# A change to a kernel

A Trainium2 kernel in raw Bass. Each change is traced through the code before it is run; then its result is given, and at the end why.

## The inputs

From the reference program:

~~~python
D_MODEL = 1024
BATCH = 1
SEQ = 256
DEPTH = 2
N_HEADS = 16
HEAD_DIM = 64
N_KV_HEADS = 4
ROT_DIM = HEAD_DIM // 4
ROPE_THETA = 500000.0
MOBA_BLOCK = 256
MOBA_TOPK = 3
MOBA_QCHUNK = 32
WINDOW = 128
D_FF = 2816
CONV_W = 3
N_A = DEPTH // 2
N_B = DEPTH - N_A
EPS = 1e-6
NEG = -1e30
DEPTH_2 = 1
N_MIXERS = 4
CHUNK = 64
CONV_K = 5
PLE_DIM = 256
GDN_QK_HEADS = 8
GDN_V_HEADS = 16
GDN_HEAD_DIM = 128
GDN_KEY_WIDTH = GDN_QK_HEADS * GDN_HEAD_DIM
GDN_VAL_WIDTH = GDN_V_HEADS * GDN_HEAD_DIM
GDN_CONV_CH = 2 * GDN_KEY_WIDTH + GDN_VAL_WIDTH
GDN_IN = GDN_CONV_CH + GDN_VAL_WIDTH + 4 * GDN_V_HEADS
M2_D_INNER = 2 * D_MODEL
M2_HEAD_DIM = 64
M2_HEADS = M2_D_INNER // M2_HEAD_DIM
M2_GROUPS = 4
M2_HEADS_PER_GROUP = M2_HEADS // M2_GROUPS
M2_STATE = 128
M2_CONV_CH = M2_D_INNER + 2 * M2_GROUPS * M2_STATE
M2_IN = M2_D_INNER + M2_CONV_CH + 2 * M2_HEADS
HG_EXPAND = 128
HG_HEADS = D_MODEL // HG_EXPAND
HG_WIDTH = HG_HEADS * HG_EXPAND
HG_IN = 5 * HG_WIDTH
GLA_HEADS = 4
def setup_inputs(seed=0):
    out = dict(first_inputs(seed))
    for name, value in second_inputs(seed + 1).items():
        if name != "x":
            out[name + "_2"] = value
    return out
def setup_inputs(seed=0):
    import zlib
    import numpy as np
    out = dict(_drawn_inputs(seed))
    spreads = {}
    factors = {'attn_norm': 8.0,
     'kv_norm': 7.343,
     'sinks_b': 33.605,
     'ffn_norm': 3.127,
     'conv_b': 5.176,
     'gdn_norm_w_2': 16.321,
     'moe_b_group_2': 64.0,
     'moe_b_router_2': 21.67}
    for name, (base, spread) in spreads.items():
        noise = np.random.default_rng([zlib.crc32(name.encode()), seed]).standard_normal(out[name].shape)
        drawn = base * np.exp(spread * noise) if base else spread * noise
        out[name] = jnp.asarray(drawn.astype(out[name].dtype))
    for name, factor in factors.items():
        out[name] = (out[name] * factor).astype(out[name].dtype)
    return out
~~~

## The kernel

This version passes the check below. Parts that the changes do not touch are left out, as marked.

~~~python
from contextlib import ExitStack
import numpy as np
import concourse.bass as bass
from concourse import mybir
F32 = mybir.dt.float32
BF16 = mybir.dt.bfloat16
I32 = mybir.dt.int32
ALU = mybir.AluOpType
ACT = mybir.ActivationFunctionType
AX = mybir.AxisListType
P = 128
T = 256
# ... lines 13 to 19 left out
GH = 8
# ... lines 21 to 95 left out
def build(nc, a, consts, comb_dram, out):
    ctx = ExitStack()
    with ctx:
# ... lines 99 to 191 left out
        ktok = sb("ktok", [P, 2, TT, P])
# ... lines 193 to 235 left out
        acc = ctx.enter_context(nc.psum_tensor("acc", [P, 4, 512], F32))
# ... lines 237 to 314 left out
        gd = Stage("gdn", GH, 4, 1, {})
        gd.fronts = sem("gdn_projected")
        (gd.gates_in, gd.gates_added, gd.gates_exp, gd.gates_set, gd.gates_summed, gd.gates_ready) = (
            sem(f"gdn_gates_{n}") for n in ("projected", "added", "exp", "set", "summed", "ready"))
        gd.qk, gd.v, gd.z = sem("gdn_qk_projected"), sem("gdn_v_projected"), gd.fronts
        (gd.first, gd.taps, gd.tanh, gd.silu, gd.ztanh, gd.zsilu, gd.zready, gd.sq) = (
            sem(f"gdn_{n}") for n in ("first_tap", "taps", "tanh", "silu", "z_tanh", "z_silu", "z_ready", "squared"))
        (gd.ss, gd.vt, gd.row, gd.qkr, gd.kq, gd.vtok, gd.gu, gd.lgr, gd.expo, gd.decay) = (
            sem(f"gdn_{n}") for n in ("norms_summed", "v_transposed", "rows_summed", "norms_ready", "kq_ready",
                                      "vtok_ready", "gU_ready", "LG_ready", "exponent_ready", "decay_ready"))
        (gd.kk, gd.kt, gd.ktok, gd.db, gd.n1, gd.am, gd.y2, gd.x2t, gd.x2) = (
# ... lines 326 to 328 left out
        (gd.g, gd.gev, gd.xg, gd.xev, gd.yg, gd.yev) = (
            sem(f"gdn_{n}") for n in ("level_row", "level_row_ready", "level_product", "level_inverse_ready",
                                      "level_product_T", "level_inverse_T_ready"))
        (gd.r1, gd.vn1, gd.vdec, gd.s, gd.sev, gd.ks, gd.rb, gd.qse, gd.r2, gd.vn2, gd.o, gd.osum, gd.orms,
# ... lines 333 to 549 left out
        def _(pe):
# ... lines 551 to 710 left out
            def delta_rule():
# ... lines 712 to 743 left out
                                            w[:, k, tile % 2 * P:(tile % 2 + 1) * P], hT[:, k, :],
                                            start=k == 0, stop=k == KT - 1)
                        else:
                            t = tile - 4
                            ins = pe.matmul(wb[:, 2, t * T:(t + 1) * T], hT[:, k, t * P:(t + 1) * P],
                                            w_z(s)[:, k, :], start=k == 0, stop=k == KT - 1)
                    if q in (3, 7, 11):
                        ins.then_inc({3: gd.qk, 7: gd.v, 11: gd.z}[q], 1)
                def norms_and_sums(i):
                    pe.wait_ge(gd.sq, i + 1)
                    pe.matmul(wb[:, 3, :], ones, sq[:].rearrange("p a b -> p (a b)"), start=True, stop=True)\
                        .then_inc(gd.ss, 1)
                    pe.wait_ge(gd.silu, 4 * (i + 1))
                    for d in range(2):
                        pe.wait_ge(gd.gu, 2 * i + d + 1)
                        pe.matmul(wb[:, d, :], ones, gU[:, d].rearrange("p t v c -> p (t v c)"),
                                  start=True, stop=True).then_inc(gd.row, 1)
                def turn_values(i):
                    pe.wait_ge(gd.zsilu, i + 1)
                    for t, v in problems():
                        ins = pe.transpose(col(wb[:, 2, :], t, v), cq[:, 2 + v, t * P:(t + 1) * P], ident)
                    ins.then_inc(gd.vt, 1)
                def products(i, s):
                    pe.wait_ge(gd.kq, 2 * (i + 1))
                    for t in range(TT):
                        ins = pe.matmul(wb[:, 3, t * T:(t + 1) * T], kq[s][:, t, 0, :],
                                        kq[s][:, t].rearrange("p a b -> p (a b)"), start=True, stop=True)
                    ins.then_inc(gd.kk, 1)
                    pe.wait_ge(gd.vtok, i + 1)
                    for t in range(TT):
                        ins = pe.transpose(wb[:, 2, t * P:(t + 1) * P], kq[s][:, t, 0, :], ident)
                    ins.then_inc(gd.kt, 1)
                def first_inverse(i):
                    for d in range(2):
                        pe.wait_ge(gd.y2, 2 * i + d + 1)
                        for t, v in problems():
                            ins = pe.transpose(col(acc[:, 2 + d, :], t, v), YI[:, d, t, v, :], ident)
                        ins.then_inc(gd.x2t, 1)
                early = 5
                def turn_output(i):
                    pe.wait_ge(gd.on, i + 1)
                    for v in range(2):
                        for t in range(TT):
                            ins = pe.transpose(wb[:, 2, (2 * v + t) * P:(2 * v + t + 1) * P], og[:, t, v, :], ident)
                    ins.then_inc(gd.ot, 1)
                def body(i, s, more):
                    chunks = list(range(early, 12)) if more else []
                    further = not isinstance(i, int) or i < GH - 2
                    def fill(n):
                        for _ in range(n):
                            if chunks:
                                proj(i + 1, 1 - s, chunks.pop(0))
                    first_chunks = list(range(early)) if further else []
                    def fill_early(n):
                        for _ in range(n):
                            if first_chunks:
                                proj(i + 2, s, first_chunks.pop(0))
                    for n in range(len(LEVELS)):
                        for d in range(2):
                            if n == 0:
                                pe.wait_ge(gd.x2, 2 * i + d + 1)
                                if d == 0:
                                    pe.wait_ge(gd.ktok, i + 1)
                                    pe.wait_ge(gd.vtok, i + 1)
                            else:
                                pe.wait_ge(gd.xev, 10 * i + 2 * (n - 1) + d + 1)
                                pe.wait_ge(gd.yev, 12 * i + 2 * (n - 1) + d + 1)
                            for t, v in problems():
                                ins = pe.matmul(col(acc[:, d, :], t, v), AM[:, d, t, v, :], XI[:, d, t, v, :],
                                                start=True, stop=True)
                            ins.then_inc(gd.g, 1)
                        fill(1)
                        for d in range(2):
                            pe.wait_ge(gd.gev, 12 * i + 2 * n + d + 1)
                            if n < len(LEVELS) - 1:
                                for t, v in problems():
                                    ins = pe.matmul(col(acc[:, 2 + d, :], t, v), YI[:, d, t, v, :],
                                                    GI[:, d, t, v, :], start=True, stop=True)
                                ins.then_inc(gd.xg, 1)
                            for t, v in problems():
# ... lines 824 to 830 stand in the diff
                    if more:
                        norms_and_sums(i + 1)
                    pe.wait_ge(gd.yev, 12 * (i + 1))
                    for t, v in problems():
                        ins = pe.matmul(col(acc[:, 0, :], t, v), YI[:, t, t, v, :], vtok[s][:, t, v, :],
                                        start=True, stop=True)
                    ins.then_inc(gd.r1, 1)
                    if more:
                        turn_values(i + 1)
                    pe.wait_ge(gd.vdec, i + 1)
                    for t in range(TT):
                        ins = pe.matmul(acc[:, 1, t * T:(t + 1) * T], ktok[:, s, t, :],
                                        vdec[:, t].rearrange("p v c -> p (v c)"), start=True, stop=True)
                    ins.then_inc(gd.s, 1)
                    pe.wait_ge(gd.sev, i + 1)
                    for which in range(2):
                        for t in range(TT):
                            ins = pe.matmul(acc[:, 2 + which, t * T:(t + 1) * T], kq[s][:, t, which, :],
                                            Sst[:, 1 - t].rearrange("p v c -> p (v c)"), start=True, stop=True)
                        ins.then_inc(gd.ks, 1)
                    if more:
                        products(i + 1, 1 - s)
                        pe.wait_ge(gd.expo, 2 * (i + 2))
                    fill_early(1)
                    pe.wait_ge(gd.rb, i + 1)
                    for t, v in problems():
                        ins = pe.matmul(col(acc[:, 0, :], t, v), YI[:, 1 - t, t, v, :], rb[:, t, v, :],
                                        start=True, stop=True)
                    ins.then_inc(gd.r2, 1)
                    fill_early(1)
                    pe.wait_ge(gd.vn2, i + 1)
                    for t, v in problems():
                        pe.matmul(col(acc[:, 1, :], t, v), QA[:, t, t, v, :], vn1[:, t, v, :],
                                  start=True, stop=False)
                        ins = pe.matmul(col(acc[:, 1, :], t, v), QA[:, 1 - t, t, v, :], vn2[:, t, v, :],
                                        start=False, stop=True)
                    ins.then_inc(gd.o, 1)
# ... lines 868 to 875 stand in the diff
                norms_and_sums(0)
                turn_values(0)
                products(0, 0)
                first_inverse(0)
                for q in range(early):
                    proj(1, 1, q)
                in_pairs(pe, GH, body)
                pe.wait_ge(gd.OT, GH)
                pe.wait_ge(gd.osum, 2 * GH)
                for f in range(GV):
                    if f == GV - 2:
                        turn_output(GH - 1)
                        pe.wait_ge(gd.OT, GH + 1)
                    if f % 8 == 0:
                        pe.wait_ge(s_wout[f // 8], 16)
                    for t in range(TT):
                        for n in range(2):
                            ins = pe.matmul(all_acc[2 * t + n], OT[:, f, t * P:(t + 1) * P],
                                            w_out(f // 8)[:, f % 8, n * 512:(n + 1) * 512],
                                            start=f == 0, stop=f == GV - 1)
                        if f == GV - 1 and t == 0:
                            ins.then_inc(s_acc, 1)
                    if f % 8 == 7:
                        ins.then_inc(s_mixed, 1)
            def experts():
                hT_plain(1)
                for t in range(TT):
                    for k in range(KT):
                        ins = pe.matmul(acc[:, 0, t * 36:(t + 1) * 36], hT[:, k, t * P:(t + 1) * P], wr[:, k, :],
                                        start=k == 0, stop=k == KT - 1)
                ins.then_inc(rt_pe, 1)
            def route():
                pe.wait_ge(rt_dve, RT_COMB)
                for t in range(TT):
                    ins = pe.transpose(acc[0:EXPERTS, 1, t * P:(t + 1) * P],
                                       comb[:, t].rearrange("p g e -> p (g e)"), ident)
                pe.wait_ge(rt_dve, RT_CHOSEN)
                for t in range(TT):
                    for tile in range(t + 1):
                        pe.matmul(acc[:, 2, t * EXPERTS:(t + 1) * EXPERTS], const("le") if tile == t else ones,
                                  chosen[:, tile, :], start=tile == 0, stop=tile == t)
                for tile in range(TT):
                    ins = pe.matmul(acc[:, 2, TT * EXPERTS:(TT + 1) * EXPERTS], ones, chosen[:, tile, :],
                                    start=tile == 0, stop=tile == TT - 1)
                ins.then_inc(rt_pe, 1)
                pe.wait_ge(rt_dve, RT_PLACES)
                for t in range(TT):
                    ins = pe.transpose(acc[0:EXPERTS, 1, T + t * P:T + (t + 1) * P], place[:, t, :], ident)
                ins.then_inc(rt_pe, 1)
                pe.wait_ge(s_combT, 1)
                pe.wait_ge(s_most, 1)
            def routed():
                def gather(j, half):
                    for k in range(4 * half, 4 * half + 4):
                        for t in range(TT):
                            ins = pe.matmul(wb[:, half, (k % 4) * P:(k % 4 + 1) * P],
                                            xres[:, t, k * P:(k + 1) * P],
                                            sel_in[:, t].rearrange("p x c -> p (x c)"),
                                            start=t == 0, stop=t == TT - 1)
                    ins.then_inc(r_gath, 1)
                def body(j, s, more):
                    half = j // 2 if isinstance(j, int) else (j - s) // 2
                    pe.wait_ge(r_xa, j + 1)
                    pe.wait_ge(r_xd, j + 1)
                    pe.wait_ge(r_front[s], 64 * (half + 1))
                    for k in range(KT):
                        for x in range(2):
                            ins = pe.matmul(wb[x * CAP:(x + 1) * CAP, 2, :].rearrange("p (h c) -> p h c", h=2),
                                            xg[:, k, x * CAP:(x + 1) * CAP], w_both(s, x)[:, k],
                                            start=k == 0, stop=k == KT - 1)
                    ins.then_inc(r_up, 1)
                    if more:
                        pe.wait_ge(r_sel, j + 2)
                        gather(j + 1, 0)
                    pe.wait_ge(r_act, j + 1)
                    for f in range(2):
                        ins = pe.transpose(wb[:, 3, f * P:(f + 1) * P], aS[:, f * P:(f + 1) * P], ident)
                    ins.then_inc(r_turned, 1)
                    if more:
                        gather(j + 1, 1)
# ... lines 956 to 1017 left out
        def _(act):
# ... lines 1019 to 1102 left out
            def delta_rule():
# ... lines 1104 to 1128 left out
                def front(i, s, step):
# ... lines 1130 to 1135 left out
                    elif step == 1:
                        tanh(i, 0)
                    elif step == 2:
# ... lines 1139 to 1144 left out
                    elif step == 3:
                        tanh(i, 2)
                    elif step == 4:
# ... lines 1148 to 1167 left out
                def keys(i, s):
                    act.wait_ge(gd.kt, i + 1)
                    act.activation(ktok[:, s].rearrange("p t c -> p (t c)"), wb[:, 2, 0:T], ACT.Copy)\
                        .then_inc(gd.ktok, 1)
# ... lines 1172 to 1176 left out
                def body(i, s, more):
# ... lines 1178 to 1191 left out
                    act.wait_ge(gd.osum, 2 * (i + 1))
# ... lines 1193 to 1278 left out
        def _(dve):
# ... lines 1280 to 1407 left out
            def delta_rule():
# ... lines 1409 to 1448 left out
                def front(i, s, step):
# ... lines 1450 to 1452 left out
                    elif step == 1:
                        taps(i, 1)
                        silu(i, 0)
                    elif step == 2:
# ... lines 1457 to 1459 left out
                    elif step == 3:
                        taps(i, 3)
                        silu(i, 2)
                    elif step == 4:
# ... lines 1464 to 1491 left out
                def body(i, s, more):
# ... lines 1493 to 1534 left out
                    dve.tensor_tensor(og[:].rearrange("p t v c -> p (t v c)"), acc[:, 1, :],
                                      qse[:].rearrange("p t v c -> p (t v c)"), ALU.add).then_inc(gd.osum, 2)
# ... lines 1537 to 1800 left out
~~~

## The check

Each version is built for the chip and then run in the instruction-level simulator with its race detector on. The run must end, and the outputs must be finite and agree with the reference within bounds. A version can fail by a data race, a semaphore race, a deadlock, NaN or inf, wrong values, a read of memory that it has not written, or a refusal by the build. The simulator fills memory that was never written with NaN and refuses most reads of bytes that still belong to an earlier tile.

## Change 1, to the kernel above

~~~diff
--- before.py
+++ after.py
@@ -824,7 +824,9 @@
                                 ins = pe.matmul(col(acc[:, d, :], t, v), GI[:, d, t, v, :],
                                                 YI[:, d, t, v, :], start=True, stop=True)
                             ins.then_inc(gd.yg, 1)
-                        if n == 0:
+                        if n == 0 and not more:
+                            turn_output(i - 1)
+                        elif n == 0:
                             fill(1)
                         elif n == 4:
                             fill(12)
@@ -868,8 +870,11 @@
                     if more:
                         first_inverse(i + 1)
                         fill_early(early)
-                        pe.wait_ge(gd.ktok, i + 2)
-                        turn_output(i)
+                        if further:
+                            pe.wait_ge(gd.ktok, i + 2)
+                            turn_output(i)
+                        else:
+                            pe.wait_ge(gd.osum, 2 * (i + 1))
                 for q in range(12):
                     proj(0, 0, q)
                 pe.wait_ge(gd.gates_ready, 1)
~~~

### Trace

1. The diff has two hunks, both in the PE's `delta_rule.body`.
   - Hunk 1: at level `n == 0` with `more` false, `fill(1)` becomes `turn_output(i - 1)`. This waits on `gd.on`, reads `og`, writes `wb[:, 2, :]` and increments `gd.ot`.
   - Hunk 2: at the end of a body with `more` true, the `gd.ktok` wait and `turn_output(i)` run only if `further`. Otherwise the PE waits for `gd.osum >= 2 * (i + 1)`. The accumulator bank concerned is `acc[:, 1, :]`.

2. Which trips change? GH = 8. `further` is false for integer `i >= 6`, and `more` is true while a next head exists. Trips 0 to 5 keep the old branch, as does any trip with a register index. Trip 6 takes the `osum` wait and trip 7 calls `turn_output(6)`. That gives seven turns for heads 0 to 6, and the tail makes `turn_output(7)`. No head is dropped or doubled, provided `in_pairs` passes integers for 6 and 7. Its text is left out, but the `isinstance` test fits a peeled last pair. The count closes on that reading.

3. Does removing `fill(1)` lose a projection? In trip 7 `more` is false, so `chunks = []` and `fill` pops nothing. Closed.

4. Can trip 7 overwrite `acc[:, 1, :]` while head 6's output is still read? At n = 0, d = 1 the PE writes `col(acc[:, d, :], t, v)`, bank 1. The reader is the DVE `tensor_tensor(og..., acc[:, 1, :], qse...)`, with `.then_inc(gd.osum, 2)`. After head 6 the count is 14, and the PE waits for 2 * 7 = 14. The increment sits on the reading instruction, so it fires on completion, as the Trainium skill's PSUM page states. Closed by `pe.wait_ge(gd.osum, 2 * (i + 1))`.

5. Can that wait hang? Head 6's `gd.o` increment is issued before the `osum` wait, and the old path waited on `gd.on`, whose data is normalized from `og`. `osum` is an earlier event of the same chain. No later PE instruction is needed for it in the printed lines. Closed.

6. Bank 2 of `wb`: `products(7, 1)` in trip 6 transposes keys into it, and ACT reads `wb[:, 2, 0:T]` with `.then_inc(gd.ktok, 1)`. The deleted wait asked for `ktok >= 8`. Trip 7 at n = 0, d = 0 has `pe.wait_ge(gd.ktok, i + 1)`, which is 8, and `pe.wait_ge(gd.vtok, i + 1)`. Both precede the moved turn. The key and value reads are finished, and no projection writes bank 2 in trip 7. Closed.

7. Is `og` right when read? `turn_output(6)` waits for `gd.on >= 7`, the same value as before. Head 7's `og` write needs `acc[:, 1, :]` from head 7's `gd.o`, issued by the PE after the turn. MATMULs complete in program order, so the turn's reads are over by then. Closed.

8. Can the later turn form a cycle? Formerly `gd.ot` reached 7 before trip 7 began. Now it follows `pe.wait_ge(gd.x2, 15)` and `16`, then `gd.gev` at 85 and 86. If the engine that evacuates head 6 waits for `ot` 7 before it supplies x2 of head 7 or gev of level 0, both stop for ever. The evacuation lines are left out on ACT and DVE. The counts give a hint: the PE waits `gd.OT >= GH`, 8, before using heads 0 to 6, then `GH + 1` for head 7. One extra increment suggests that something beside the eight copies also raises `gd.OT`. The copy's position against level 0 is not printed. No cycle is shown, yet this stays open.

9. Did the early `gd.on` wait order anything else? Trip 7's `gd.g` no longer follows head 6's normalization. The PE's own writes at n = 0 go to `acc` banks 0 and 1. Bank 0 was last read for `vn2`, and `pe.wait_ge(gd.vn2, i + 1)` covers it. Banks 2 and 3 were already written by `first_inverse(7)` before the old `on` wait. SBUF scratch shared between other engines is in left-out lines.

10. Tail: `pe.wait_ge(gd.OT, GH)` precedes `turn_output(GH - 1)`, so bank 2 is not rewritten before head 6's copy. `pe.wait_ge(gd.osum, 2 * GH)` still guards `all_acc`. Both totals are unchanged.

11. Weighing: the riskiest new access is the level-0 write to `acc[:, 1, :]` in trip 7, closed by the new `osum` wait; bank 2 is closed by the `ktok` wait at 8. The remaining danger is a deadlock from step 8, in unseen lines. The printed lines show no fault, so a pass is forecast.

Verdict before the run: it passes the check (chance of passing: 70 in 100).

### Result

The version passed the check.

## Why change 1 passed

A near version failed with a data race:

~~~text
PsumBankConflict: PSUM bank conflict (core 0): PE WRITE(acc) and the earlier DVE READ(acc) both use PSUM bank 1, partitions 0-31, and nothing orders them: the earlier instruction is DVE instruction #1073 and engine PE is only synchronized with DVE instructions through #1072.
Prior Instruction I-6867 : DVE TensorTensor out=[dt.float32@work_set+10752:[[12416, 128], [1, 512]]] in=[dt.float32@acc_set+512:[[2048, 128], [1, 512]], dt.float32@work_set+10240:[[12416, 128], [1, 512]]] op=AluOpType.add  update:S[gdn_output_ready]+=2
[cut]
~~~

From that version to this one:

~~~diff
--- before.py
+++ after.py
@@ -874,4 +874,6 @@
                             pe.wait_ge(gd.ktok, i + 2)
                             turn_output(i)
+                        else:
+                            pe.wait_ge(gd.osum, 2 * (i + 1))
                 for q in range(12):
                     proj(0, 0, q)
~~~

The place most easily broken is PSUM bank 1 at the boundary between head 6 and head 7. In trip 7, level 0 with d = 1 writes `col(acc[:, d, :], t, v)`, while the DVE's `tensor_tensor` into `og` reads `acc[:, 1, :]` for head 6. Formerly `turn_output(i)` at the end of the body made the PE wait for `gd.on`, and so for that add. Change 1 moves this turn behind the level-0 writes. The line `pe.wait_ge(gd.osum, 2 * (i + 1))` takes its place: seven adds of 2 make 14, and the increment sits on the reading instruction itself.

The near version lacks only this `else` branch. Its message names the unordered reader: a DVE add from `acc` bank 1 with `update:S[gdn_output_ready]+=2`, instruction #1073, while the PE is synchronized only through #1072. The PE write is not identified; it is likely the level-0, d = 1 product of the last head.

The deciding rule comes from the message and the Trainium skill's PSUM page: two engines may not use one bank and quadrant at once. On a chip that collision would raise an error and may corrupt data (not run).

The trace in hindsight. The forecast was right. Step 4 decided it: it names the bank, the reader, the writer and the count 14, and the near version's message confirms the reader and the bank. Step 9 is incomplete where it says that the PE's writes at n = 0 go to `acc` banks 0 and 1: the `gd.xg` products of that level also write banks 2 and 3, through `acc[:, 2 + d, :]`. The forecast does not depend on it. Step 2 assumed that `in_pairs` passes integers for the last trips, and step 8 guessed at the unseen lines that raise `gd.OT`; both rested on left-out lines. The run settles step 8's doubt: no cycle arose from the later turn. It also leaves no race seen in the scratch buffers that step 9 left open, as far as the simulator checks.

To carry over. When a PE step is moved past later matmuls, list every read that its semaphore wait also ordered. For each PSUM bank those matmuls write, find a wait that covers the read, such as one on the reading instruction's own increment, before the first write.
